# A change to a kernel

A Trainium2 kernel in raw Bass. Each change is traced through the code before it is run; then its result is given, and at the end why.

## The inputs

From the reference program:

~~~python
D_MODEL = 1024
BATCH = 1
SEQ = 512
DEPTH = 1
HG_HEADS = 4
HG_KDIM = 128
HG_VDIM = 128
HG_WIDTH = HG_HEADS * HG_KDIM
HG_CHUNK = 64
ATT_GROUPS = ((128, 1), (512, 4), (2048, 16))
ATT_HEADS_PER_GROUP = 4
ATT_HEAD_DIM = 128
N_ATT_HEADS = ATT_HEADS_PER_GROUP * len(ATT_GROUPS)
ATT_QKV_WIDTH = N_ATT_HEADS * ATT_HEAD_DIM
ATT_WIDTH = ATT_HEADS_PER_GROUP * ATT_HEAD_DIM
ATT_BLOCK = 128
ALIBI_MAX = 8.0
COL_WIDTHS = (HG_WIDTH, HG_WIDTH, HG_HEADS * HG_VDIM, HG_HEADS * HG_VDIM,
              ATT_QKV_WIDTH, ATT_QKV_WIDTH, ATT_QKV_WIDTH, D_MODEL, D_MODEL)
IN_COLS = sum(COL_WIDTHS)
D_FF = 2816
CONV_W = 3
N_MOD = 6
EPS = 1e-6
kernel_name = "hybrid_hgrn2_dilated_attn_convffn_adaln"
_drawn_inputs = setup_inputs
def setup_inputs(seed: int = 0) -> dict:
    key = jax.random.key(seed)
    ks = jax.random.split(key, 18)
    nrm = jax.random.normal
    f32 = jnp.float32
    D = D_MODEL
    return {
        "x": nrm(ks[0], (BATCH, SEQ, D), f32),
        "c": nrm(ks[1], (BATCH, D), f32),
        "w_ada": nrm(ks[2], (DEPTH, D, N_MOD * D), f32) * (0.5 * D ** -0.5),
        "b_ada": nrm(ks[3], (DEPTH, N_MOD * D), f32) * 0.01,
        "g_norm_mix": 1.0 + 0.02 * nrm(ks[4], (DEPTH, D), f32),
        "w_in": nrm(ks[5], (DEPTH, D, IN_COLS), f32) * D ** -0.5,
        "lb_logits": 0.1 * nrm(ks[6], (DEPTH + 1, HG_WIDTH), f32),
        "g_hg_norm": 1.0 + 0.02 * nrm(ks[7], (DEPTH, HG_HEADS, HG_VDIM), f32),
        "w_branch_a": nrm(ks[8], (DEPTH, HG_HEADS * HG_VDIM, D), f32) * (HG_HEADS * HG_VDIM) ** -0.5,
        "w_branch_b": nrm(ks[9], (DEPTH, ATT_WIDTH, D), f32) * ATT_WIDTH ** -0.5,
        "w_out": nrm(ks[10], (DEPTH, D, D), f32) * D ** -0.5,
        "g_norm_ffn": 1.0 + 0.02 * nrm(ks[11], (DEPTH, D), f32),
        "w_up": nrm(ks[12], (DEPTH, D, 2 * D_FF), f32) * D ** -0.5,
        "conv_w": nrm(ks[13], (DEPTH, CONV_W, D_FF), f32) * CONV_W ** -0.5,
        "conv_b": 0.01 * nrm(ks[14], (DEPTH, D_FF), f32),
        "w_down": nrm(ks[15], (DEPTH, D_FF, D), f32) * D_FF ** -0.5,
        "g_final": 1.0 + 0.02 * nrm(ks[16], (D,), f32),
    }
def setup_inputs(seed=0):
    import zlib
    import numpy as np
    out = dict(_drawn_inputs(seed))
    spreads = {}
    factors = {'b_ada': 3.143,
     'g_norm_mix': 4.412,
     'lb_logits': 8.0,
     'g_hg_norm': 7.074,
     'g_norm_ffn': 13.767,
     'conv_b': 39.059,
     'g_final': 8.287}
    for name, (base, spread) in spreads.items():
        noise = np.random.default_rng([zlib.crc32(name.encode()), seed]).standard_normal(out[name].shape)
        drawn = base * np.exp(spread * noise) if base else spread * noise
        out[name] = __import__('jax').numpy.asarray(drawn.astype(out[name].dtype))
    for name, factor in factors.items():
        out[name] = (out[name] * factor).astype(out[name].dtype)
    return out
~~~

## The kernel

This version passes the check below. Parts that the changes do not touch are left out, as marked.

~~~python
from contextlib import ExitStack
import numpy as np
import concourse.bass as bass
from concourse import mybir
F32 = mybir.dt.float32
F32R = mybir.dt.float32r
I8 = mybir.dt.int8
ALU = mybir.AluOpType
ACT = mybir.ActivationFunctionType
AX_X = mybir.AxisListType.X
P = 128
D = 1024
S = 512
KT = D // P
TT = S // P
# ... lines 16 to 24 left out
FT = D_FF // P
EPS = 1e-6
# ... lines 27 to 31 left out
U_PAIR = 6
U_HG = U_PAIR + 3 * PAIRS
U_GA = U_HG + 2
U_GB = U_GA + 4
# ... lines 36 to 38 left out
U_UP = U_OUT + 4
# ... lines 40 to 49 left out
SLOT_STAT = U_PAIR + 3 * PAIRS + 2
# ... lines 51 to 53 left out
OUT_HALVES = ((1, 0), (2, 1), (1, 1), (2, 0), (3, 0), (3, 1))
MOD_SLOT, MOD_TWICE = 17, (19, 20, 22, 23, 26)
MOD_UNITS = {}
# ... lines 57 to 62 stand in the diff
def score_banks(p):
    return 2 if p // 2 == 0 else 1
def plan_banks():
    uses, table, turn = [0] * 8, {}, {"gemm": 0, "small": 0, "rows": 0, "start": 0, "mod1": 0, "fourth": 0, "turn": 0, "out": 0}
    def use(name, pool):
        banks = {"gemm": (0, 1, 2), "small": (3, 4, 5, 6, 7), "rows": (2,), "start": (3, 4),
                 "mod1": (5,), "fourth": (7,),
                      "turn": (4, 5, 6, 7), "out": (4, 5, 6, 7, 0, 1, 2, 3)}[pool]
        b = banks[turn[pool] % len(banks)]
        turn[pool] += 1
        table[name] = (b, uses[b])
        uses[b] += 1
    use("cT", "mod1")
# ... lines 76 to 83 stand in the diff
        if u >= 2:
            for t in range(tiles_of(u)):
                use(("g", u, t), "gemm")
# ... lines 87 to 91 left out
    for half in range(2):
# ... lines 93 to 101 left out
def tiles_of(u):
    if U_PAIR <= u < U_HG:
        p, what = divmod(u - U_PAIR, 3)
# ... lines 105 to 143 left out
BANKS = plan_banks()
# ... lines 145 to 152 left out
def layer_kernel(nc, x, c, w_ada, b_ada, g_norm_mix, w_in, lb_logits, g_hg_norm, w_branch_a, w_branch_b, w_out,
                 g_norm_ffn, w_up, conv_w, conv_b, w_down, g_final, out):
    with ExitStack() as ctx:
# ... lines 156 to 159 left out
        whi = [at(f"w_hi{i}", 136 + 8 * i, [P, 2048], F32R) for i in range(2)]
        wlo = [at(f"w_lo{i}", 152 + 8 * i, [P, 2048], F32R) for i in range(2)]
# ... lines 162 to 164 left out
        h_hi = at("h_hi", 168, [P, KT, S], F32R)
        h_lo = at("h_lo", 184, [P, KT, S], F32R)
        x_in = at("x_in", 0, [P, TT, D])
        xn_in = at("xn_in", 16, [P, TT, D])
        ada = [at(f"ada{j}", 32 + 16 * j, [P, KT, 512]) for j in range(KT // 2)]
        part = at("part", 96, [P, 2, 512])
# ... lines 171 to 222 left out
        B_ADA, G_MIX, G_FFN, G_HG, LB, N_VEC = 0, 48, 56, 64, 68, 76
        off = 200.0
        def small(name, cols, rows=P, dt=F32):
# ... lines 226 to 229 left out
        ident = small("ident", P)
        ones = small("ones", P)
# ... lines 232 to 236 left out
        vec_rows = small("vec_rows", P, N_VEC)
        conv_rows = small("conv_rows", P, 88)
        vec = small("vec", N_VEC)
        convc = small("convc", 88)
        mod = small("mod", 48)
        csig = small("csig", 8)
        csilu = small("csilu", 8)
        lbd = small("lbd", 4)
        lb = small("lb", 4)
        oml = small("oml", 4)
        a1 = small("a1", 8)
        a2 = small("a2", 8)
        gp = small("gp", 16)
        ssq = small("ssq", 12)
        ssp = small("ssp", 16)
        mean0 = small("mean0", 4)
        rstd = small("rstd", 12)
# ... lines 254 to 258 left out
        mhalf = small("mhalf", 4)
        inv = at("inv", 62, [HEADS, S])
        assert BASE + off * KB <= nc.sbuf_usable_end, off
        bank = [ctx.enter_context(nc.psum_tensor(f"bank{i}", [P, 512], F32)) for i in range(8)]
        def sem(name):
            return ctx.enter_context(nc.semaphore(name))
        full = [sem(f"bank_full{b}") for b in range(8)]
# ... lines 266 to 272 stand in the diff
        out_used = sem("out_weights_used")
# ... lines 274 to 280 stand in the diff
        mod1_done = sem("mod1_done")
        mod2_done = sem("mod2_done")
        part_chain = [sem("part_chain0"), sem("part_chain1")]
# ... lines 284 to 287 left out
        glast_done = sem("glast_done")
        pchain = sem("pool_chain")
        csig_done, lbd_done = sem("csig_done"), sem("lbd_done")
# ... lines 291 to 297 stand in the diff
        mean0_done = sem("mean0_done")
        h_hi_done = sem("h_hi_done")
        h_lo_done = [sem(f"h_lo{k}") for k in range(KT)]
# ... lines 301 to 320 left out
        def claim(eng, name):
            b, n = BANKS[name]
            if n:
                eng.wait_ge(free[b], n)
            return bank[b]
        def filled(ins, name):
            ins.then_inc(full[BANKS[name][0]], 1)
        def ready(eng, name):
            b, n = BANKS[name]
            eng.wait_ge(full[b], n + 1)
            return bank[b]
        def release(ins, name):
            ins.then_inc(free[BANKS[name][0]], 1)
# ... lines 334 to 339 stand in the diff
        def h2_part(half, k):
            return h_tmp2[k // 2 % 2][:, k % 2, HALF[half]]
        def h2_low_engine(half, k):
# ... lines 343 to 346 left out
            eng.wait_ge(h2_lo_done[half][h2_low_engine(half, k)], h2_low_count(half, k))
        def tiles_by_parity(a, parity):
            tokens = a[:, :, :].rearrange("p h (pr two tok) -> p (h pr) two tok", two=2, tok=P)[:, :, parity, :]
# ... lines 350 to 357 stand in the diff
            if u < U_HG:
                p, what = divmod(u - U_PAIR, 3)
                return cols_of(w_in, (C_AQ, C_AK, C_AV)[what] + 256 * p)
            if u < U_GA:
                return cols_of(w_in, C_HG + 256 * (u - U_HG))
            if u < U_A:
                return cols_of(w_in, C_GATES + 256 * (u - U_GA))
            if u < U_OUT:
                w, j = (w_branch_a, u - U_A) if u < U_B else (w_branch_b, u - U_B)
                return w[0][:, 512 * j:512 * j + 512].rearrange("(k p) c -> p k c", p=P)
            c, kh = divmod(u - U_OUT, 2)
            return w_out[0][512 * kh:512 * kh + 512, 512 * c:512 * c + 512].rearrange("(k p) c -> p k c", p=P)
        x_tok = x[0].rearrange("(t p) d -> p t d", p=P)
        out_tok = out[0].rearrange("(t p) d -> p t d", p=P)
# ... lines 372 to 379 stand in the diff
                width = src.shape[2]
                sp.dma_start(raw[slot][:, :].rearrange("p (k c) -> p k c", c=width), src).then_inc(raw_in[slot], 16)
# ... lines 382 to 416 stand in the diff
                    load_unit(u, unit_source(u), u % 2)
                if u == U_B + 2:
                    ready(sp, ("g", U_B - 1, 3))
                    sp.wait_ge(yblo_done, HEADS)
                    sp.dma_start(x1[:, :, :], x_tok).then_inc(x_again, 16)
                    sp.dma_start(gf_row[:, :], g_final.rearrange("(a d) -> a d", a=1).broadcast_to([P, D])).then_inc(gf_in, 16)
                if u == SLOT_BC + 3:
                    sp.wait_ge(crow_done, 1)
                    sp.dma_start(wg_dram, m_row[:, :, :]).then_inc(wg_out, 16)
                    sp.wait_ge(wg_out, 16)
# ... lines 427 to 429 left out
                if SLOT_BC + 3 < u <= SLOT_BC + 5:
                    h = u - SLOT_BC - 2
                    sp.wait_ge(ybfull_done, h - 1)
# ... lines 433 to 435 left out
                for n in MOD_UNITS.get(u - 1, ()):
                    if n >= MOD_FIRST + 2:
                        sp.wait_ge(part_done, n - MOD_FIRST - 1)
                    sp.dma_start(ada2[n % 2][:, :, :], cols_of(w_ada, 256 * n)).then_inc(ada2_in[n % 2], 16)
# ... lines 440 to 456 left out
        def _(pool):
            n_chain = [0]
            def link(ins):
                n_chain[0] += 1
                ins.then_inc(pchain, 1)
                pool.wait_ge(pchain, n_chain[0])
# ... lines 463 to 470 left out
            def inverse_root(first, n):
                cols = slice(first, first + n)
                link(pool.tensor_scalar(rstd[:, cols], ssq[:, cols], 1.0 / D, EPS, ALU.mult, ALU.add))
                pool.tensor_tensor(rstd[:, cols], rstd[:, cols], mhalf[:, 0:n], ALU.pow).then_inc(rstd_done, 1)
# ... lines 475 to 495 left out
            def low_h(k):
                pool.wait_ge(h_hi_done, k + 1)
                pool.tensor_tensor(h_lo[:, k, :], h_part(k), h_hi[:, k, :].bitcast(F32),
                                   ALU.subtract).then_inc(h_lo_done[k], 1)
            def low_h2(half, k):
                pool.wait_ge(h2_hi_done, half * KT + k + 1)
                pool.tensor_tensor(h_lo[:, k, HALF[half]], h2_part(half, k), h_hi[:, k, HALF[half]].bitcast(F32),
                                   ALU.subtract).then_inc(h2_lo_done[half][1], 1)
            def root2(t):
                pool.wait_ge(ssq_done, t + 1)
                pool.tensor_tensor(rstd[:, TT + t:TT + t + 1], ssq[:, TT + t:TT + t + 1], mhalf[:, 0:1],
                                   ALU.pow).then_inc(rstd_done, 1)
            def low_part(u, slot):
                pool.wait_ge(hi_done, u + 1)
                for i in range(4):
                    cols = slice(512 * i, 512 * i + 512)
# ... lines 512 to 519 stand in the diff
                    pool.wait_ge(hi_share, 2 * j + u + 1)
                else:
                    pool.wait_ge(hi_done, u + 1)
# ... lines 523 to 534 stand in the diff
                low_part(u, u % 2)
                build_masks(levels)
            with pool.Fori(0, U_UP // 2 - 3) as i:
# ... lines 538 to 556 left out
            def final_weight(t, cols):
                pool.wait_ge(x2_done, 2 * t + (2 if cols.stop == D else 1))
                pool.tensor_tensor(xg[:, t, cols], x1[:, t, cols], gf_row[:, cols], ALU.mult).then_inc(xg_done, 1)
            def last_root(t):
                col = 2 * TT + t
                pool.wait_ge(mean_last, t - (TT - 2) + 1)
                pool.tensor_tensor(rstd[:, col:col + 1], ssq[:, col:col + 1], mhalf[:, 0:1], ALU.pow).then_inc(rstd_done, 1)
            for t, cols in ((0, slice(0, D)), (1, slice(0, 512))):
                final_weight(t, cols)
                pool.wait_ge(sq_done, TT + 2 * t + 2)
# ... lines 567 to 574 left out
        def _(act):
            def high_part(slot, landed):
                act.wait_ge(raw_in[slot], landed - 16)
                act.activation(whi[slot][:, :], raw[slot][:, :], ACT.Copy).then_inc(hi_done, 1)
            def unit_high(u):
# ... lines 580 to 586 left out
                        act.wait_ge(out_used, c + 1)
                elif u > 2:
                    ready(act, ("g", u - 2, tiles_of(u - 2) - 1))
# ... lines 590 to 609 stand in the diff
            evacuated(act, "cT")
# ... lines 611 to 625 stand in the diff
                if u in (SLOT_HVT + 1, SLOT_HVT + 2):
                    for t in range(2 * (u - SLOT_HVT) - 2, 2 * (u - SLOT_HVT)):
                        b = ready(act, ("hvT", t))
                        release(act.activation(hv[:, t, :], b[:, :], ACT.Copy), ("hvT", t))
# ... lines 630 to 640 left out
                if u == SLOT_O + 1:
                    for h in range(HEADS):
                        b = ready(act, ("o", h))
                        src, dst = (a.rearrange("p (pr two tok) -> p pr two tok", two=2, tok=P)
# ... lines 645 to 647 left out
                if u == SLOT_SS + 1:
# ... lines 649 to 651 left out
                    for h in range(HEADS):
                        evacuated(act, ("ss", h))
                        act.activation(o_rs[:, h, :], o_rs[:, h, :], ACT.Exp, scale=-0.5).then_inc(rs_done, 1)
# ... lines 655 to 723 left out
            def evacuate(u):
# ... lines 725 to 756 left out
                elif U_GA <= u < U_A:
                    dst, u0 = (sga, U_GA) if u < U_GB else (sgb, U_GB)
# ... lines 759 to 763 left out
                elif U_B <= u < U_OUT:
                    if u == U_B:
                        act.wait_ge(yblo_done, HEADS)
                    for t in range(4):
                        f = 4 * (u - U_B) + t
                        act.wait_ge(mfull_done, f + 1)
                        act.activation(m_hi[:, f, :], sgb[:, f, :], ACT.Copy).then_inc(mhi_done, 1)
# ... lines 771 to 785 left out
            def row_square(c, t):
                cols = slice(512 * c, 512 * c + 512)
                evacuated(act, ("out", c, t))
# ... lines 789 to 795 stand in the diff
                k = 2 * j
                act.wait_ge(h2_tmp_done, half * KT // 2 + j + 1)
                act.activation(h_hi[:, k, HALF[half]], h2_part(half, k), ACT.Copy).then_inc(h2_hi_done, 1)
# ... lines 799 to 802 left out
                release(act.activation(h2_part(half, k), b[:, 256:512], ACT.Identity, scale=a2[:, k:k + 1],
                                       bias=mod[:, 24 + k:25 + k]), ("xT2", half, j))
                evacuated(act, ("xT2", half, j))
                act.activation(h_hi[:, k, HALF[half]], h2_part(half, k), ACT.Copy).then_inc(h2_hi_done, 1)
# ... lines 807 to 814 left out
            CW = convc[:, :]
            with act.Fori(0, FT // 2) as i:
                for t in range(2):
                    bk, n = BANKS[f"gate{t}"]
                    act.wait_ge(full[bk], i + (n + 1))
                    act.activation(conv[:, t, :], bank[bk][:, :], ACT.Identity,
                                   scale=CW[:, bass.ds(2 * i + (2 * FT + t), 1)],
                                   bias=CW[:, bass.ds(2 * i + (3 * FT + t), 1)]).then_inc(conv0_done, 1)
# ... lines 823 to 827 left out
                for t in range(2):
                    bk, n = BANKS[f"val{t}"]
                    act.wait_ge(free[bk], i + (n + 1))
                    act.activation(act_hi[:, bass.ds(2 * i + t, 1), :].rearrange("p a s -> p (a s)"), gelu[:, t, :],
                                   ACT.Copy).then_inc(ahi_done, 1)
# ... lines 833 to 835 left out
            def scaled_out(t, cols, landed):
                act.wait_ge(xg_done, t + 1)
                act.activation(x1[:, t, cols], xg[:, t, cols], ACT.Copy,
                               scale=rstd[:, 2 * TT + t:2 * TT + t + 1]).then_inc(landed, 1)
            def square(t, half):
                act.wait_ge(x2_done, 2 * t + half + 1)
                cols = slice(512 * half, 512 * half + 512)
                act.activation(squares[:, t, cols], x1[:, t, cols], ACT.Square,
                               accum_out=ssp[:, 2 * t + half:2 * t + half + 1]).then_inc(sq_done, 1)
# ... lines 845 to 861 stand in the diff
            def mm(o, lhsT, rhs, start=True, stop=True, **kw):
                return pe.matmul(o, lhsT, rhs, start=start, stop=stop, **kw)
            def transpose(o, i):
                return pe.transpose(o, i, ident[0:i.shape[0], 0:i.shape[0]])
# ... lines 866 to 869 left out
            def vector_rows():
                pe.wait_ge(vec_in, 16 * 7)
                b = claim(pe, "vec")
                transpose(b[:, 0:N_VEC], vec_rows[:, :])
                filled(transpose(b[:, N_VEC:N_VEC + 88], conv_rows[:, :]), "vec")
            def modulation(b, col, n, sums):
                pe.wait_ge(part_done, n - MOD_FIRST + 1)
                for t in range(2):
# ... lines 878 to 897 stand in the diff
            def three_passes(o, lhs, rhs, k, last_k, start=None, skip=False):
                for i, (a, bb) in enumerate(((0, 0), (0, 1), (1, 0))):
                    ins = mm(o, lhs[a], rhs[bb], start=(k == 0 and i == 0) if start is None else start and i == 0,
                             stop=k == last_k and i == 2, skip_group_check=skip)
# ... lines 902 to 921 left out
            def first_two_tiles(u, width):
                slot = 2 if u == 2 else u % 2
                hi, lo = (w[slot][:, :].rearrange("p (k c) -> p k c", c=width) for w in (whi, wlo))
# ... lines 925 to 998 left out
            def small(u):
# ... lines 1000 to 1060 left out
                for p in range(PAIRS):
# ... lines 1062 to 1076 left out
                    if u == s + 1:
                        for hh in range(2):
                            pe.wait_ge(prob_done, 2 * p + hh + 1)
                            bb = [claim(pe, ("T", p, hh, j)) for j in range(score_banks(p))]
# ... lines 1081 to 1086 left out
                    if u == s + 2:
# ... lines 1088 to 1093 left out
                        for hh in range(2):
# ... lines 1095 to 1098 left out
                            for n, (q, k) in enumerate(blocks):
                                first = n == 0 or blocks[n - 1][0] != q
                                last = n == len(blocks) - 1 or blocks[n + 1][0] != q
# ... lines 1102 to 1111 left out
                if u in (SLOT_STAT, SLOT_STAT + 1):
                    name, src = (("mT", nmax), ("sT", ssum))[u - SLOT_STAT]
# ... lines 1114 to 1119 left out
                if u in (SLOT_ROW, SLOT_ROW + 1):
                    w = u - SLOT_ROW
                    pe.wait_ge(gp_done, 1)
                    for i in range(2):
# ... lines 1124 to 1127 left out
                        filled(ins, ("row", w, i))
                if u - 1 in MOD_UNITS:
                    b = claim(pe, ("mod2", u - 1))
# ... lines 1131 to 1170 stand in the diff
                small(u)
            def two_banks(name):
                return [BANKS[f"{name}{t}"] for t in range(2)]
            def up_step(bks, parts, k, cols, last):
                for t, (bk, _) in enumerate(bks):
# ... lines 1176 to 1179 left out
            def up_tiles(name, half, i):
                parts = unit_parts(2 * i + U_UP + half, half, 256)
# ... lines 1182 to 1185 left out
            def first_values():
                hi, lo = (w[1][:, :].rearrange("p (k c) -> p k c", c=256) for w in (whi, wlo))
                pe.wait_ge(hi_done, U_UP + 2)
                for bk, n in two_banks("val"):
                    pe.wait_ge(free[bk], n)
                for k in range(KT):
                    for t, (bk, _) in enumerate(two_banks("val")):
                        for a in (h_hi, h_lo):
                            mm(bank[bk][:, :], hi[:, k, t * P:(t + 1) * P], a[:, k, :], k == 0 and a is h_hi, False,
                               skip_group_check=True)
                pe.wait_ge(lo_done, U_UP + 2)
                for t, (bk, _) in enumerate(two_banks("val")):
                    for k in range(KT):
                        ins = mm(bank[bk][:, :], lo[:, k, t * P:(t + 1) * P], h_hi[:, k, :], False, k == KT - 1,
                                 skip_group_check=True)
                    ins.then_inc(full[bk], 1)
            parts = unit_parts(U_UP, 0, 256)
# ... lines 1203 to 1214 left out
            for i in range(FT // 2):
                u = U_DOWN + i
                parts = unit_parts(u, u % 2, 1024)
# ... lines 1218 to 1232 left out
        def _(dve):
            n_chain = [0]
            def link(ins):
                n_chain[0] += 1
                ins.then_inc(dchain, 1)
                dve.wait_ge(dchain, n_chain[0])
            tt, ts, stt = dve.tensor_tensor, dve.tensor_scalar, dve.scalar_tensor_tensor
# ... lines 1240 to 1244 left out
            def partial_sums(unit, sums):
                for k in range(KT):
                    dst = sums if k % 2 == 0 else unit[:, 1, :]
                    sc = csilu[:, k:k + 1]
                    if k >= 2:
                        dve.wait_ge(part_chain[k % 2], n_part[k % 2])
                        ins = stt(dst, unit[:, k, :], sc, dst, ALU.mult, ALU.add)
                    else:
                        ins = ts(dst, unit[:, k, :], sc, None, ALU.mult)
                    ins.then_inc(part_chain[k % 2], 1)
                    n_part[k % 2] += 1
# ... lines 1256 to 1288 stand in the diff
                tt(h_lo[:, k, :], h_part(k), h_hi[:, k, :].bitcast(F32), ALU.subtract).then_inc(h_lo_done[k], 1)
            def low_h2(half, k):
# ... lines 1291 to 1312 stand in the diff
            link(ts(oml[:, :], lb[:, :], -1.0, 1.0, ALU.mult, ALU.add))
            def make_h2(half, k):
                b = ready(dve, ("xT2", half, k // 2))
                if k >= 4:
                    h2_low_wait(dve, half, k - 4)
                ts(h2_part(half, k), b[:, 0:256], a2[:, k:k + 1], mod[:, 24 + k:25 + k], ALU.mult, ALU.add).then_inc(h2_tmp_done, 1)
            def small_results(u):
# ... lines 1320 to 1326 left out
                if u - 2 in MOD_UNITS:
# ... lines 1328 to 1334 left out
                    tt(mod[:, cols], mod[:, cols], vec[:, cols], ALU.add).then_inc(mod2_done, 1)
                if u == max(MOD_UNITS) + 2:
# ... lines 1337 to 1339 left out
                    ts(gp[:, 8:16], mod[:, 40:48], 1.0, None, ALU.add).then_inc(gp_done, 1)
# ... lines 1341 to 1610 left out
            def merged_low(f):
                dve.wait_ge(mhi_done, f + 1)
                tt(m_lo[:, f, :], sgb[:, f, :], m_hi[:, f, :].bitcast(F32), ALU.subtract).then_inc(mlo_done, 1)
            def mean_square(t):
                dve.wait_ge(ssp_done, TT + t + 1)
# ... lines 1616 to 1622 stand in the diff
                link(ts(mean0[:, :], ssp[:, :].rearrange("p (t v) -> p t v", v=4)[:, :, 0], 1.0 / D, EPS, ALU.mult, ALU.add))
                residual(1, 0)
# ... lines 1625 to 1663 left out
            CW = convc[:, :]
            with dve.Fori(0, FT // 2) as i:
                for t in range(2):
# ... lines 1667 to 1673 left out
                    stt(tt_, bank[bk][:, 0:S - 2], CW[:, bass.ds(2 * i + t, 1)], tt_, ALU.mult,
                        ALU.add).then_inc(free[bk], 1)
                for t in range(2):
# ... lines 1677 to 1679 left out
                    tt(gelu[:, t, :], gelu[:, t, :], bank[bk][:, :], ALU.mult).then_inc(free[bk], 1)
                for t in range(2):
                    dve.wait_ge(ahi_done, 2 * i + t + 1)
                    hi = act_hi[:, bass.ds(2 * i + t, 1), :].rearrange("p a s -> p (a s)")
                    lo = act_lo[:, bass.ds(2 * i + t, 1), :].rearrange("p a s -> p (a s)")
                    tt(lo, gelu[:, t, :], hi.bitcast(F32), ALU.subtract).then_inc(alo_done, 1)
# ... lines 1686 to 1691 left out
            def first_mean(t):
                col = 2 * TT + t
                dve.wait_ge(sq_done, TT + 2 * t + 1)
                link(ts(ssq[:, col:col + 1], ssp[:, 2 * t:2 * t + 1], 1.0 / D, EPS, ALU.mult, ALU.add))
            def full_mean(t):
                col = 2 * TT + t
                dve.wait_ge(sq_done, TT + 2 * t + 2)
                stt(ssq[:, col:col + 1], ssp[:, 2 * t + 1:2 * t + 2], 1.0 / D, ssq[:, col:col + 1], ALU.mult,
# ... lines 1700 to 1706 stand in the diff
                for half in range(2):
                    cols = slice(512 * half, 512 * half + 512)
                    b = ready(dve, ("y", t, half))
                    link(tt(b[:, :], b[:, :], g2_row[:, cols], ALU.mult))
                    tt(x1[:, t, cols], x1[:, t, cols], b[:, :], ALU.add).then_inc(x2_done, 1)
# ... lines 1712 to 1736 left out
~~~

## The check

Each version is built for the chip and then run in the instruction-level simulator with its race detector on. The run must end, and the outputs must be finite and agree with the reference within bounds. A version can fail by a data race, a semaphore race, a deadlock, NaN or inf, wrong values, a read of memory that it has not written, or a refusal by the build. The simulator fills memory that was never written with NaN and refuses most reads of bytes that still belong to an earlier tile.

## Change 1, to the kernel above

~~~diff
--- before.py
+++ after.py
@@ -57,6 +57,7 @@
 for _u in range(MOD_SLOT, MOD_SLOT + 11):
     _n = MOD_FIRST + sum(len(v) for v in MOD_UNITS.values())
     MOD_UNITS[_u] = tuple(range(_n, _n + (2 if _u in MOD_TWICE else 1)))
+MOD_GROUPS = ((0,), (1,), (2, 3), (4, 5), (6, 7))
 def pair(p):
     g = p // 2
     return g, 2 * (p % 2), ORDER[g]
@@ -76,8 +77,8 @@
     use("vec", "rows")
     for k in range(KT):
         use(("xT", 0, k), "start")
-    for j in range(KT // 2):
-        use(("mod1", j), "mod1")
+    for g in range(len(MOD_GROUPS)):
+        use(("mod1", g), "mod1")
     for u, t, pool in ((0, 0, "gemm"), (0, 1, "gemm"), (1, 0, "gemm"), (1, 1, "fourth")):
         use(("g", u, t), pool)
     for u in range(U_UP):
@@ -266,7 +267,7 @@
         free = [sem(f"bank_free{b}") for b in range(8)]
         raw_in = [sem(f"raw_in{i}") for i in range(2)]
         hi_done = sem("hi_done")
-        share_in = [sem(f"share_in{j}") for j in range(KT // 2)]
+        share_in = [[sem(f"share_in{j}_{u}") for u in range(2)] for j in range(KT // 2)]
         hi_share, lo_share = sem("hi_share"), sem("lo_share")
         lo_done = sem("lo_done")
         down_used = sem("down_used")
@@ -274,7 +275,8 @@
         x_in_s = [sem(f"x_landed{t}") for t in range(TT)]
         x_again = sem("x_again")
         c_in, vec_in = sem("c_in"), sem("vec_in")
-        ada_in = [[sem(f"ada_in{j}_{half}") for half in range(2)] for j in range(KT // 2)]
+        ada_in = [[sem(f"ada_in{g}_{q}") for q in range(4)] for g in range(len(MOD_GROUPS))]
+        first_root = sem("first_root")
         pair_done = sem("ada_pair_summed")
         ada2_in = [sem(f"ada2_in{i}") for i in range(2)]
         part_done = sem("part_done")
@@ -291,7 +293,7 @@
         lb_done = sem("lb_done")
         sq_done = sem("sq_done")
         rstd_done = sem("rstd_done")
-        xn_done = [sem("xn_act"), sem("xn_dve")]
+        xn_done = [sem(f"xn_done{t}") for t in range(TT)]
         xn2_done = [sem(f"xn_ffn_tile{t}") for t in range(TT)]
         h2_tmp_done, h2_hi_done = sem("h2_tmp_done"), sem("h2_hi_done")
         h2_lo_done = [[sem(f"h2_lo_{eng}_half{half}") for eng in ("dve", "pool")] for half in range(2)]
@@ -334,6 +336,9 @@
         def evacuated(eng, name):
             b, n = BANKS[name]
             eng.wait_ge(free[b], n + 1)
+        def group_columns(g):
+            k0, n = MOD_GROUPS[g][0], len(MOD_GROUPS[g]) * P
+            return ada[k0 // 2][:, :, 256 * (k0 % 2):256 * (k0 % 2) + 2 * n]
         def h_part(k):
             return h_tmp[:, k % 4, :]
         HALF = [slice(0, S // 2), slice(S // 2, S)]
@@ -350,8 +355,8 @@
             return tokens
         def in_blocks(tokens, half):
             return tokens.rearrange("p n (blk pos tok) -> p n blk pos tok", pos=2, tok=half)
-        def cols_of(w, c0):
-            return w[0][:, bass.ds(c0, 256)].rearrange("(k p) c -> p k c", p=P)
+        def cols_of(w, c0, n=256):
+            return w[0][:, bass.ds(c0, n)].rearrange("(k p) c -> p k c", p=P)
         def unit_source(u):
             if u < U_PAIR:
                 return cols_of(w_in, 256 * u)
@@ -372,8 +377,6 @@
         block = ctx.enter_context(nc.Block())
         @block.sync
         def _(sp):
-            def rows(dst, r0, src, n):
-                sp.dma_start(dst[r0:r0 + n, :], src).then_inc(vec_in, 16)
             def load_unit(u, src, slot):
                 sp.wait_ge(hi_done, u - 1)
                 sp.wait_ge(lo_done, u - 1)
@@ -382,35 +385,24 @@
             def group_rows(h):
                 sp.dma_start(wg[h % 2][:, :, :], wg_dram[h:h + 1].broadcast_to([P, NG, S])).then_inc(wg_in[h % 2], 16)
             sp.dma_start(c_rows[:, :], c.rearrange("b (k p) -> (b k) p", p=P)).then_inc(c_in, 16)
-            for t in range(TT):
-                sp.dma_start(x_in[:, t, :], x_tok[:, t, :]).then_inc(x_in_s[t], 16)
-            def ada_half(j, half):
-                ks = slice(4 * half, 4 * half + 4)
+            def ada_quarter(g, q):
+                ks = slice(2 * q, 2 * q + 2)
+                k0, n = MOD_GROUPS[g][0], len(MOD_GROUPS[g]) * P
                 for i in range(2):
-                    sp.dma_start(ada[j][:, ks, 256 * i:256 * i + 256],
-                                 cols_of(w_ada, D * i + 256 * j)[:, ks, :]).then_inc(ada_in[j][half], 16)
+                    sp.dma_start(group_columns(g)[:, ks, n * i:n * i + n],
+                                 cols_of(w_ada, D * i + P * k0, n)[:, ks, :]).then_inc(ada_in[g][q], 16)
             def first_shares(j):
                 for u in range(2):
                     sp.dma_start(raw[u][:, 512 * j:512 * j + 512].rearrange("p (k c) -> p k c", c=256),
-                                 unit_source(u)[:, 2 * j:2 * j + 2, :]).then_inc(share_in[j], 16)
-            for half in range(2):
-                ada_half(0, half)
-            rows(vec_rows, B_ADA, b_ada.rearrange("l (k p) -> (l k) p", p=P), 48)
-            rows(vec_rows, G_MIX, g_norm_mix.rearrange("l (k p) -> (l k) p", p=P), 8)
-            rows(vec_rows, G_FFN, g_norm_ffn.rearrange("l (k p) -> (l k) p", p=P), 8)
-            rows(vec_rows, G_HG, g_hg_norm.rearrange("l h p -> (l h) p"), 4)
-            rows(vec_rows, LB, lb_logits.rearrange("l (k p) -> (l k) p", p=P), 8)
-            rows(conv_rows, 0, conv_w.rearrange("l j (k p) -> (l j k) p", p=P), 66)
-            rows(conv_rows, 66, conv_b.rearrange("l (k p) -> (l k) p", p=P), 22)
-            first_shares(0)
-            for half in range(2):
-                ada_half(1, half)
-            for j in range(2, KT // 2):
-                ada_half(j, 0)
-                first_shares(j - 1)
-                ada_half(j, 1)
-            first_shares(KT // 2 - 1)
-            ready(sp, ("mod1", 1))
+                                 unit_source(u)[:, 2 * j:2 * j + 2, :]).then_inc(share_in[j][u], 16)
+            for t in range(TT):
+                sp.dma_start(x_in[:, t, :], x_tok[:, t, :]).then_inc(x_in_s[t], 16)
+            for g in range(len(MOD_GROUPS)):
+                for q in range(4):
+                    ada_quarter(g, q)
+                if g != 1:
+                    first_shares(max(g - 1, 0))
+            ready(sp, ("mod1", 2))
             sp.dma_start(raw[2][:, :].rearrange("p (k c) -> p k c", c=256), unit_source(2)).then_inc(raw_in[0], 16)
             for u in range(U_UP):
                 if u >= 3:
@@ -512,8 +504,10 @@
                     ins = pool.tensor_tensor(wlo[slot][:, cols], raw[slot][:, cols], whi[slot][:, cols].bitcast(F32),
                                              ALU.subtract)
                 ins.then_inc(lo_done, 1)
-            pool.wait_ge(sq_done, TT)
-            inverse_root(0, TT)
+            for t in range(TT):
+                pool.wait_ge(sq_done, t + 1)
+                link(pool.tensor_scalar(rstd[:, t:t + 1], ssq[:, t:t + 1], 1.0 / D, EPS, ALU.mult, ALU.add))
+                pool.tensor_tensor(rstd[:, t:t + 1], rstd[:, t:t + 1], mhalf[:, 0:1], ALU.pow).then_inc(first_root, 1)
             def low_share(j, u):
                 cols = slice(512 * j, 512 * j + 512)
                 if j < KT // 2 - 1:
@@ -523,12 +517,14 @@
                 pool.tensor_tensor(wlo[u][:, cols], raw[u][:, cols], whi[u][:, cols].bitcast(F32),
                                    ALU.subtract).then_inc(lo_share if j < KT // 2 - 1 else lo_done, 1)
             for j in range(KT // 2):
+                if j < KT // 2 - 1:
+                    low_h(2 * j)
+                    if j:
+                        low_h(2 * j + 1)
                 low_share(j, 0)
                 low_share(j, 1)
-                if 0 < j < KT // 2 - 1:
-                    low_h(2 * j)
-                if j < KT // 2 - 1:
-                    low_h(2 * j + 1)
+                if j == 0:
+                    low_h(1)
             low_part(2, 2)
             build_distances()
             for u, levels in ((3, (0,)), (4, (1, 2)), (5, (3, 4, 5, 6))):
@@ -590,20 +586,29 @@
                     if u == 3:
                         act.wait_ge(hi_done, 3)
                 high_part(u % 2, 16 * (u // 2 + 1))
+            def rows(dst, r0, src, n):
+                act.dma_start(dst[r0:r0 + n, :], src).then_inc(vec_in, 16)
+            rows(vec_rows, B_ADA, b_ada.rearrange("l (k p) -> (l k) p", p=P), 48)
+            rows(vec_rows, G_MIX, g_norm_mix.rearrange("l (k p) -> (l k) p", p=P), 8)
+            rows(vec_rows, G_FFN, g_norm_ffn.rearrange("l (k p) -> (l k) p", p=P), 8)
+            rows(vec_rows, G_HG, g_hg_norm.rearrange("l h p -> (l h) p"), 4)
+            rows(vec_rows, LB, lb_logits.rearrange("l (k p) -> (l k) p", p=P), 8)
+            rows(conv_rows, 0, conv_w.rearrange("l j (k p) -> (l j k) p", p=P), 66)
+            rows(conv_rows, 66, conv_b.rearrange("l (k p) -> (l k) p", p=P), 22)
             b = ready(act, "cT")
             act.activation(csig[:, :], b[:, 0:KT], ACT.Sigmoid).then_inc(csig_done, 1)
-            def first_h(j):
-                act.wait_ge(mod1_done, j + 1)
-                for k in (2 * j, 2 * j + 1):
-                    b = ready(act, ("xT", 0, k))
-                    if k >= 4:
-                        act.wait_ge(h_lo_done[k - 4], 1)
-                    release(act.activation(h_part(k), b[:, :], ACT.Identity, scale=a1[:, k:k + 1],
-                                           bias=mod[:, k:k + 1]), ("xT", 0, k))
-                    evacuated(act, ("xT", 0, k))
-                    act.activation(h_hi[:, k, :], h_part(k), ACT.Copy).then_inc(h_hi_done, 1)
+            def first_h(k):
+                act.wait_ge(mod1_done, [k in g for g in MOD_GROUPS].index(True) + 1)
+                b = ready(act, ("xT", 0, k))
+                if k >= 4:
+                    act.wait_ge(h_lo_done[k - 4], 1)
+                release(act.activation(h_part(k), b[:, :], ACT.Identity, scale=a1[:, k:k + 1],
+                                       bias=mod[:, k:k + 1]), ("xT", 0, k))
+                evacuated(act, ("xT", 0, k))
+                act.activation(h_hi[:, k, :], h_part(k), ACT.Copy).then_inc(h_hi_done, 1)
             def high_share(j, u):
                 cols = slice(512 * j, 512 * j + 512)
+                act.wait_ge(share_in[j][u], 16)
                 act.activation(whi[u][:, cols], raw[u][:, cols],
                                ACT.Copy).then_inc(hi_share if j < KT // 2 - 1 else hi_done, 1)
             act.wait_ge(consts, 1)
@@ -611,15 +616,19 @@
             for t in range(TT):
                 act.wait_ge(x_in_s[t], 16)
                 act.activation(squares[:, t, :], x_in[:, t, :], ACT.Square, accum_out=ssq[:, t:t + 1]).then_inc(sq_done, 1)
-            act.wait_ge(rstd_done, 1)
-            for t in range(TT - 1):
-                act.activation(xn_in[:, t, :], x_in[:, t, :], ACT.Copy, scale=rstd[:, t:t + 1]).then_inc(xn_done[0], 1)
+            t = TT - 1
+            act.wait_ge(first_root, TT)
+            act.activation(xn_in[:, t, :], x_in[:, t, :], ACT.Copy, scale=rstd[:, t:t + 1]).then_inc(xn_done[t], 1)
             for j in range(KT // 2):
-                act.wait_ge(share_in[j], 16 * 2)
-                high_share(j, 0)
+                if j == 0:
+                    high_share(j, 0)
+                first_h(2 * j)
+                if j:
+                    first_h(2 * j + 1)
+                    high_share(j, 0)
                 high_share(j, 1)
-                first_h(j)
                 if j == 0:
+                    first_h(1)
                     act.wait_ge(lbd_done, 1)
                     act.activation(lb[:, :], lbd[:, :], ACT.Sigmoid).then_inc(lb_done, 1)
             def small_results(u):
@@ -789,7 +798,7 @@
                 act.activation(xn_ffn[:, t, cols], x1[:, t, cols], ACT.Square,
                                accum_out=ssp[:, 4 * t + c:4 * t + c + 1]).then_inc(ssp_done, 1)
             def xn_again(t, cols):
-                act.wait_ge(rstd_done, 2 + t)
+                act.wait_ge(rstd_done, 1 + t)
                 act.activation(xn_ffn[:, t, cols], x1[:, t, cols], ACT.Copy,
                                scale=rstd[:, TT + t:TT + t + 1]).then_inc(xn2_done[t], 1)
             def high_pair(half, j):
@@ -845,17 +854,17 @@
             for t in range(2):
                 for half in range(2):
                     square(t, half)
-            act.wait_ge(rstd_done, 2 + TT)
+            act.wait_ge(rstd_done, 1 + TT)
             scaled_out(0, slice(0, D), y_done)
             for half in range(2):
                 square(2, half)
-            act.wait_ge(rstd_done, 3 + TT)
+            act.wait_ge(rstd_done, 2 + TT)
             scaled_out(1, slice(0, 512), y_last[1, 0])
             square(TT - 1, 0)
-            act.wait_ge(rstd_done, 4 + TT)
+            act.wait_ge(rstd_done, 3 + TT)
             scaled_out(2, slice(512, D), y_last[2, 1])
             square(TT - 1, 1)
-            act.wait_ge(rstd_done, 5 + TT)
+            act.wait_ge(rstd_done, 4 + TT)
             scaled_out(TT - 1, slice(0, 512), y_last[3, 0])
         @block.tensor
         def _(pe):
@@ -878,20 +887,28 @@
                     cols = slice((col + t) * P, (col + t + 1) * P)
                     ins = transpose(b[:, cols], sums[:, t * P:(t + 1) * P])
                 return ins
-            def first_modulation(j):
-                b = claim(pe, ("mod1", j))
-                pe.wait_ge(pair_done, j + 1)
-                for t in range(4):
-                    ins = mm(b[:, t:t + 1], part[:, j % 2, t * P:(t + 1) * P], ones[:, 0:1])
-                filled(ins, ("mod1", j))
+            def first_modulation(g):
+                b = claim(pe, ("mod1", g))
+                pe.wait_ge(pair_done, g + 1)
+                for t in range(2 * len(MOD_GROUPS[g])):
+                    ins = mm(b[:, t:t + 1], part[:, g % 2, t * P:(t + 1) * P], ones[:, 0:1])
+                filled(ins, ("mod1", g))
+            def full_rate(n):
+                for i in range(n):
+                    mm(bank[BANKS["g", 0, 0][0]][:, :], ident[:, :], xn_in[:, i % TT, 0:S])
             def transposed_x(k):
                 b = claim(pe, ("xT", 0, k))
-                if k == 0:
-                    pe.wait_ge(xn_done[0], TT - 1)
-                    pe.wait_ge(xn_done[1], 1)
                 for t in range(TT):
                     ins = transpose(b[:, t * P:(t + 1) * P], xn_in[:, t, k * P:(k + 1) * P])
                 filled(ins, ("xT", 0, k))
+            def first_transposes():
+                bb = [claim(pe, ("xT", 0, k)) for k in range(2)]
+                for t in range(TT):
+                    pe.wait_ge(xn_done[t], 1)
+                    for k in range(2):
+                        ins = transpose(bb[k][:, t * P:(t + 1) * P], xn_in[:, t, k * P:(k + 1) * P])
+                        if t == TT - 1:
+                            filled(ins, ("xT", 0, k))
             def unit_parts(u, slot, width):
                 pe.wait_ge(lo_done, u + 1)
                 return [w[slot][:, :].rearrange("p (k c) -> p k c", c=width) for w in (whi, wlo)]
@@ -1131,40 +1148,66 @@
                     for i, n in enumerate(MOD_UNITS[u - 1]):
                         ins = modulation(b, 2 * i, n, part2[n % 4])
                     filled(ins, ("mod2", u - 1))
-            def growing_products(j, u):
-                if j < KT // 2 - 1:
-                    pe.wait_ge(lo_share, 2 * j + u + 1)
+            def growing_products(u, k, w, a):
+                j = k // 2
+                hi, lo = (s[u][:, :].rearrange("p (k c) -> p k c", c=256) for s in (whi, wlo))
+                if w is wlo:
+                    if j < KT // 2 - 1:
+                        pe.wait_ge(lo_share, 2 * j + u + 1)
+                    else:
+                        pe.wait_ge(lo_done, u + 1)
+                elif a is h_lo:
+                    pe.wait_ge(h_lo_done[k], 1)
                 else:
-                    pe.wait_ge(lo_done, u + 1)
-                parts = [w[u][:, :].rearrange("p (k c) -> p k c", c=256) for w in (whi, wlo)]
-                if j == 0:
-                    for t in range(2):
-                        claim(pe, ("g", u, t))
-                def both_tiles(k, w, a, stop):
-                    for t in range(2):
-                        o = bank[BANKS["g", u, t][0]]
-                        ins = mm(o[:, :], w[:, k, t * P:(t + 1) * P], a[:, k, :], k == 0 and w is parts[0] and a is h_hi, stop,
-                                 skip_group_check=True)
-                        if stop:
-                            filled(ins, ("g", u, t))
-                for k in (2 * j, 2 * j + 1):
                     pe.wait_ge(h_hi_done, k + 1)
-                    both_tiles(k, parts[0], h_hi, False)
-                    both_tiles(k, parts[1], h_hi, False)
-                    pe.wait_ge(h_lo_done[k], 1)
-                    both_tiles(k, parts[0], h_lo, k == KT - 1)
-            for k in range(2):
+                    if j < KT // 2 - 1:
+                        pe.wait_ge(hi_share, 2 * j + u + 1)
+                    else:
+                        pe.wait_ge(hi_done, u + 1)
+                first, last = k == 0 and w is whi and a is h_hi, k == KT - 1 and w is wlo
+                for t in range(2):
+                    o = claim(pe, ("g", u, t)) if first else bank[BANKS["g", u, t][0]]
+                    ins = mm(o[:, :], (lo if w is wlo else hi)[:, k, t * P:(t + 1) * P], a[:, k, :], first, last,
+                             skip_group_check=True)
+                    if last:
+                        filled(ins, ("g", u, t))
+            high, h_low, w_low = (whi, h_hi), (whi, h_lo), (wlo, h_hi)
+            vector_rows()
+            first_transposes()
+            first_modulation(0)
+            full_rate(2)
+            for u in range(2):
+                growing_products(u, 0, *high)
+            first_modulation(1)
+            for u in range(2):
+                growing_products(u, 0, *h_low)
+            for u in range(2):
+                growing_products(u, 0, *w_low)
+            for u in range(2):
+                growing_products(u, 1, *high)
+            for k in (2, 3):
                 transposed_x(k)
-            vector_rows()
-            for j in range(KT // 2):
-                first_modulation(j)
-                if j:
-                    growing_products(j - 1, 1)
-                if j < KT // 2 - 1:
-                    for k in (2 * j + 2, 2 * j + 3):
-                        transposed_x(k)
-                growing_products(j, 0)
-            growing_products(KT // 2 - 1, 1)
+            for what in (h_low, w_low):
+                for u in range(2):
+                    growing_products(u, 1, *what)
+            first_modulation(2)
+            for g in (2, 3):
+                for k in MOD_GROUPS[g]:
+                    for u in range(2):
+                        growing_products(u, k, *high)
+                for k in MOD_GROUPS[g + 1]:
+                    transposed_x(k)
+                for k in MOD_GROUPS[g]:
+                    for u in range(2):
+                        growing_products(u, k, *h_low)
+                first_modulation(g + 1)
+                for u in range(2):
+                    for k in MOD_GROUPS[g]:
+                        growing_products(u, k, *w_low)
+            for u in range(2):
+                for what in (high, h_low, w_low):
+                    for k in MOD_GROUPS[-1]:
+                        growing_products(u, k, *what)
             for u in range(U_UP):
                 if u >= 2:
                     products(u)
@@ -1256,33 +1299,32 @@
                 for i in range(2):
                     dve.wait_ge(part_chain[i], n_part[i])
                 tt(sums, sums, unit[:, 1, :], ALU.add).then_inc(part_done, 1)
-            def pair_sums(j):
-                acc = bank[6][:, :]
-                if j:
-                    dve.wait_ge(pair_done, j)
-                if j >= 2:
-                    ready(dve, ("mod1", j - 2))
+            def group_sums(g):
+                n = 2 * len(MOD_GROUPS[g]) * P
+                acc = bank[6][:, 0:n]
+                if g:
+                    dve.wait_ge(pair_done, g)
+                if g >= 2:
+                    ready(dve, ("mod1", g - 2))
                 for k in range(KT):
-                    if k % 4 == 0:
-                        dve.wait_ge(ada_in[j][k // 4], 16 * 2)
+                    if k % 2 == 0:
+                        dve.wait_ge(ada_in[g][k // 2], 16 * 2)
                     sc = csilu[:, k:k + 1]
+                    src = group_columns(g)[:, k, :]
                     if k == 0:
-                        link(ts(acc, ada[j][:, k, :], sc, None, ALU.mult))
+                        link(ts(acc, src, sc, None, ALU.mult))
                     elif k < KT - 1:
-                        link(stt(acc, ada[j][:, k, :], sc, acc, ALU.mult, ALU.add))
+                        link(stt(acc, src, sc, acc, ALU.mult, ALU.add))
                     else:
-                        stt(part[:, j % 2, :], ada[j][:, k, :], sc, acc, ALU.mult, ALU.add).then_inc(pair_done, 1)
-                    if j == 1 and k == 1:
-                        low_h(0)
-                    if j > 1 and k == 1:
-                        modulated(j - 1)
-            def modulated(j):
-                b = ready(dve, ("mod1", j))
-                cols, scales = slice(2 * j, 2 * j + 2), slice(KT + 2 * j, KT + 2 * j + 2)
-                tt(mod[:, cols], b[:, 0:2], vec[:, B_ADA + 2 * j:B_ADA + 2 * j + 2], ALU.add)
-                release(tt(mod[:, scales], b[:, 2:4], vec[:, B_ADA + KT + 2 * j:B_ADA + KT + 2 * j + 2], ALU.add), ("mod1", j))
-                evacuated(dve, ("mod1", j))
-                stt(a1[:, cols], mod[:, scales], 1.0, vec[:, G_MIX + 2 * j:G_MIX + 2 * j + 2], ALU.add,
+                        stt(part[:, g % 2, 0:n], src, sc, acc, ALU.mult, ALU.add).then_inc(pair_done, 1)
+            def modulated(g):
+                b = ready(dve, ("mod1", g))
+                k0, n = MOD_GROUPS[g][0], len(MOD_GROUPS[g])
+                cols, scales = slice(k0, k0 + n), slice(KT + k0, KT + k0 + n)
+                tt(mod[:, cols], b[:, 0:n], vec[:, B_ADA + k0:B_ADA + k0 + n], ALU.add)
+                release(tt(mod[:, scales], b[:, n:2 * n], vec[:, B_ADA + KT + k0:B_ADA + KT + k0 + n], ALU.add), ("mod1", g))
+                evacuated(dve, ("mod1", g))
+                stt(a1[:, cols], mod[:, scales], 1.0, vec[:, G_MIX + k0:G_MIX + k0 + n], ALU.add,
                     ALU.mult).then_inc(mod1_done, 1)
             def low_h(k):
                 dve.wait_ge(h_hi_done, k + 1)
@@ -1291,22 +1333,23 @@
                 dve.wait_ge(h2_hi_done, half * KT + k + 1)
                 tt(h_lo[:, k, HALF[half]], h2_part(half, k), h_hi[:, k, HALF[half]].bitcast(F32),
                    ALU.subtract).then_inc(h2_lo_done[half][0], 1)
-            dve.wait_ge(rstd_done, 1)
-            t = TT - 1
-            dve.wait_ge(x_in_s[t], 16)
-            ts(xn_in[:, t, :], x_in[:, t, :], rstd[:, t:t + 1], None, ALU.mult).then_inc(xn_done[1], 1)
-            for j in range(KT // 2):
-                pair_sums(j)
-                if j == 0:
-                    b = ready(dve, "vec")
-                    link(dve.tensor_copy(vec[:, :], b[:, 0:N_VEC]))
-                    release(dve.tensor_copy(convc[:, :], b[:, N_VEC:N_VEC + 88]), "vec")
-                    tt(lbd[:, :], vec[:, LB:LB + 4], vec[:, LB + 4:LB + 8], ALU.subtract).then_inc(lbd_done, 1)
-                    modulated(0)
-            modulated(KT // 2 - 1)
+            def scaled_x(t):
+                dve.wait_ge(first_root, t + 1)
+                dve.wait_ge(x_in_s[t], 16)
+                ts(xn_in[:, t, :], x_in[:, t, :], rstd[:, t:t + 1], None, ALU.mult).then_inc(xn_done[t], 1)
+            scaled_x(0)
+            b = ready(dve, "vec")
+            link(dve.tensor_copy(vec[:, :], b[:, 0:N_VEC]))
+            release(dve.tensor_copy(convc[:, :], b[:, N_VEC:N_VEC + 88]), "vec")
+            tt(lbd[:, :], vec[:, LB:LB + 4], vec[:, LB + 4:LB + 8], ALU.subtract).then_inc(lbd_done, 1)
+            for t in range(1, TT - 1):
+                scaled_x(t)
+            for g in range(len(MOD_GROUPS)):
+                group_sums(g)
+                modulated(g)
             for k in (KT - 2, KT - 1):
                 low_h(k)
-            ready(dve, ("mod1", 2))
+            ready(dve, ("mod1", 3))
             dve.wait_ge(raw_in[0], 16)
             dve.tensor_copy(whi[2][:, :], raw[2][:, :]).then_inc(hi_done, 1)
             dve.wait_ge(lb_done, 1)
@@ -1616,7 +1659,7 @@
                 stt(ssq[:, TT + t:TT + t + 1], ssp[:, 4 * t + 1:4 * t + 2], 1.0 / D, mean0[:, t:t + 1], ALU.mult,
                     ALU.add).then_inc(ssq_done, 1)
             def xn_again(t, cols):
-                dve.wait_ge(rstd_done, 2 + t)
+                dve.wait_ge(rstd_done, 1 + t)
                 ts(xn_ffn[:, t, cols], x1[:, t, cols], rstd[:, TT + t:TT + t + 1], None, ALU.mult).then_inc(xn2_done[t], 1)
             def last_tiles():
                 dve.wait_ge(ssp_done, TT)
@@ -1700,7 +1743,7 @@
                     ALU.add).then_inc(mean_last, 1)
             def weighted_out(t, half):
                 cols = slice(512 * half, 512 * half + 512)
-                dve.wait_ge(rstd_done, 2 + TT + t)
+                dve.wait_ge(rstd_done, 1 + TT + t)
                 stt(x1[:, t, cols], x1[:, t, cols], rstd[:, 2 * TT + t:2 * TT + t + 1], gf_row[:, cols], ALU.mult,
                     ALU.mult).then_inc(y_last[t, half], 1)
             for t in range(TT):
~~~

### Trace

1. Hunks in order.
 - `MOD_GROUPS` gives five groups, so bank 5 holds `cT` and then five `mod1` uses.
 - Semaphores: `share_in[j][u]`, `ada_in[g][q]`, `first_root` and `xn_done[t]`.
 - `group_columns` and `cols_of(..., n)` change the `ada` slices.
 - SP: ada quarters and shares are reissued, and the vector rows move to ACT's DMA queue.
 - Pool: per-tile roots on `first_root`, and `low_h`/`low_share` in a new order.
 - ACT: one `first_h(k)` per k, and `high_share` moved behind `first_h` for j ≥ 1.
 - `rstd_done` thresholds drop by one.
 - PE: `full_rate`, `first_transposes` and split `growing_products`.
 - DVE: `group_sums`, `modulated(g)`, `scaled_x`, and `ready(dve, ("mod1", 3))`.

2. Slices. For g=0, k0=0 and n=128, giving `ada[0][:, :, 0:256]`. For g=1, k0=1 gives columns 256:512. For g=2, k0=2 and n=256 give all of `ada[1]`; g=4 gives `ada[3]`. The sources start at `D*i + 128*k0` with width n, so shift and scale halves land side by side. Each `ada_in[g][q]` gets two DMAs, 32 in total, and DVE waits for 32 before k=2q. The full count covers both landings.

3. Shares. `if g != 1: first_shares(max(g - 1, 0))` issues j = 0, 1, 2, 3 once each. Each semaphore gets 16 and `act.wait_ge(share_in[j][u], 16)` takes it whole. The rows are 48+8+8+4+8 = 76 and 66+22 = 88, seven DMAs, matching `pe.wait_ge(vec_in, 16 * 7)`.

4. Does moving `ready(sp, ("mod1", 1))` to 2 free the same bytes? Group 2 is columns (2, 3), which is `ada[1]`, so `ada[0]` and `ada[1]` are consumed, as before. Likewise ("mod1", 3) is the end of `ada[2]`. The address of `raw[2]` is in an omitted line, but the protected extent is unchanged.

5. Roots. Pool increments `first_root` once per tile. `scaled_x(t)` waits t+1 for t=0..2, and ACT waits 4 for t=3. The old single `rstd_done` increment disappears, and the printed waits go from 2+t to 1+t and from 2+TT to 1+TT, consistently.

6. PE start. `first_transposes` claims banks 3 and 4, and waits each `xn_done[t]`, so later `transposed_x` needs no such wait. `full_rate(2)` writes bank 0 without a claim. That bank is the first gemm bank with use 0, `xn_in` tiles 0 and 1 are ready, and no other engine is shown on it then. The next PE write there is k=0 with `first` true, whose start clears the bits and overwrites. Nothing stale survives.

7. Banks. ("g",1,0) lies in bank 2 after `vec`; its claim waits for DVE's release. `acc = bank[6]` is not in the start, mod1, fourth or early gemm pools. `part[g % 2]` is rewritten for g ≥ 2 only after `ready(dve, ("mod1", g - 2))`.

8. Deadlock, first trip. PE: transposes, `first_modulation(0)`, then k=0 high needs `h_hi_done` 1 and `hi_share` 1 and 2. ACT gives `high_share(0,0)`, `first_h(0)`, `high_share(0,1)`. `first_h(1)` needs `mod1_done` 2, so it needs `first_modulation(1)`, which PE issues right after the k=0 high products. Pool's `low_h(0)`, `low_share(0,0)`, `low_share(0,1)` unblock PE's k=0 low products.

9. Middle and last trips. For g=2, `hi_share` thresholds are 3 and 4 and `lo_share` 3 and 4; the transposes of 4 and 5 claim banks ACT released at k=2, 3. At j=3 ACT needs `mod1_done` 5 and the transposes of 6 and 7, which PE issues in the g=3 trip before anything from j=3. No cycle appears. `last` is k=7 with `wlo`, which comes last per u, so each bank is filled once.

10. Now the counter `hi_done`. Its first three increments come from two engines. At j=3 ACT does `ACT.Copy).then_inc(hi_share if j < KT // 2 - 1 else hi_done, 1)` for u=0 and u=1. DVE does `dve.tensor_copy(whi[2][:, :], raw[2][:, :]).then_inc(hi_done, 1)`. Waits at 1 and 2 stand in Pool's `low_share(3, u)` (`pool.wait_ge(hi_done, u + 1)`) and in PE's `growing_products` (`pe.wait_ge(hi_done, u + 1)`). These need ACT's two increments to precede DVE's.

11. What ordered them before? The old ACT loop ran `high_share(j, 0)`, `high_share(j, 1)`, then `first_h(j)`. DVE reaches its copy after `low_h(7)`, which waits `h_hi_done` 8, an increment of `first_h` for k=7. ACT is a strict FIFO queue, so both shares of j=3 preceded that increment, and the count 1, 2, 3 was fixed.

12. Does that hold now? For j=3 the new ACT order is `first_h(6)`, `first_h(7)`, `high_share(3, 0)`, `high_share(3, 1)`. `h_hi_done` 8 is therefore reached before either share starts. DVE then does `low_h(6)`, `low_h(7)`, and waits ("mod1", 3) and `raw_in[0]` 16.

13. Could one of those remaining waits order the copy? ("mod1", 3) is filled by PE before the k=6 and 7 products. `raw_in[0]` comes from unit 2's DMA, issued behind the shares' DMAs, but its landing does not wait for ACT's copies in `high_share(3, u)`. Before that DMA SP also waits on nothing from `high_share(3, u)`. In addition `high_share(3, 0)` waits `share_in[3][0]`, which can land late. No printed line orders DVE's increment after ACT's.

14. Consequence. DVE's increment may bring `hi_done` to 1 while `whi[0]` columns 1536:2048 are unwritten. Pool and PE would then pass and read them. In likely timing ACT's 512-column copy is shorter than DVE's two subtractions plus a 2048-column copy, so values may come out right. The wait can nonetheless be met by different increments, which is independent of timing. `low_part(2, 2)` waiting 3 is unaffected, since it takes all three.

15. Other shared counters: `hi_share` is incremented by ACT alone, `lo_share` and the printed early `lo_done` by Pool alone, `pair_done` and `mod1_done` by DVE alone, `h_lo_done[k]` once per k. None has the same trouble.

16. Forecast: slices, banks, counts and issue orders close. The fault is the lost order on `hi_done`, certain on the code's ordering relation, while wrong bytes need an unfavourable schedule. A semaphore race is expected to be reported first.

Verdict before the run: it fails with a semaphore race (chance of passing: 9 in 100).

### Result

The version failed with a semaphore race.

~~~text
SemaphoreRace: PE (I-1646) waits for semaphore $118 hi_done >= 1, which can be met by Activation (I-814) (incremented it to 1) and also by DVE (I-5645) (incremented it to 3): on hardware the wait may pass after either.
~~~

## Why change 1 failed

Another version passed the same check. Against the failing version:

~~~diff
--- before.py
+++ after.py
@@ -1350,6 +1350,7 @@
             for k in (KT - 2, KT - 1):
                 low_h(k)
             ready(dve, ("mod1", 3))
+            dve.wait_ge(hi_done, 2)
             dve.wait_ge(raw_in[0], 16)
             dve.tensor_copy(whi[2][:, :], raw[2][:, :]).then_inc(hi_done, 1)
             dve.wait_ge(lb_done, 1)
~~~

`hi_done` has two incrementers. ACT's `high_share(3, u)` adds one for u=0 and one for u=1; DVE's `dve.tensor_copy(whi[2][:, :], raw[2][:, :]).then_inc(hi_done, 1)` adds the third.

PE's `pe.wait_ge(hi_done, u + 1)` in `growing_products` is the likely site of I-1646, with u=0. It means "`whi[0]` is complete", which holds only if ACT comes first.

Before the change ACT ran both shares and then `first_h(3)`. DVE's `low_h(7)` waited for `h_hi_done` 8, so its copy came after both shares. Now ACT runs `first_h(6)`, `first_h(7)` and only then the two shares. `h_hi_done` 8 no longer covers them, and neither ("mod1", 3) nor `raw_in[0]` does. The message gives counts 1 and 3 on the simulated schedule; on another, DVE's increment is the first.

The added `dve.wait_ge(hi_done, 2)` makes DVE's increment always the third. That cures the order rather than silencing the check.

The deciding rule, one wait met by different increments, comes from the message. A chip could be harmed: the Trainium skill's overview says engines run in parallel and synchronize only through semaphores, so PE or Pool could read unwritten columns of `whi[0]`. Actual damage is not run.

The trace in hindsight. The forecast was right. Steps 10 to 13 decided it: three increments of `hi_done` from two engines, then `first_h(7)` reaching `h_hi_done` 8 before either j=3 share, with ("mod1", 3) and `raw_in[0]` ordering nothing. The recount gives the same numbers: row sums 76 and 88, seven DMAs, `hi_share` thresholds 3 and 4, `mod1_done` 5 at j=3.

The message's counts of 1 and 3 agree with step 14's remark that ACT likely wins in time; that remark was a guess. Step 4 rested on a left-out address for `raw[2]`, which the passing version leaves as it is. No second fault was named. The one-line repair settles the doubts over slices, banks and `full_rate` for the simulator only.

To carry over. When an engine's instructions are reordered, list each semaphore that a second engine also increments, and check whether that engine's increment was ordered only by a count the moved instructions used to precede.
